# Row softmax of given attention scores, multiplied by values per head

A Trainium2 kernel in Tile, and a series of changes to it. Each change is traced through the code, then its result is given.

The loop over `n0` takes 24 passes of four heads, as `K` = 2 pairs, with two heads sharing the 128 partitions and `R` = 16 score rows per partition. ScalarE writes exponentials as fp16 into eight `p_bufs`, TensorE transposes them into `psT`, VectorE copies them to `pt`, and TensorE multiplies by `vones`, whose extra ones columns give the row sums. VectorE inverts the sums into `seen` and writes `out_bufs`, while SP DMAs load scores for the next pass and values for the pass after it and store results, and GpSimd spreads `v_sb` into `vones`. The framework derives semaphores from tile accesses except where `apart` declares two instructions independent; `queue`, `in_line` and `branch_at` add edges that fix only compile-time order. The exponentials are taken without a row maximum, so `fold` and `judge` check sums and values, and `general` recomputes everything when a partition is out of range.

## The reference

~~~python
import numpy as np
def setup_inputs():
    batch, n_heads, seq, head_dim = 8, 12, 1024, 64
    return {
        "scores": np.random.randn(batch, n_heads, seq, seq).astype(np.float32),
        "v": np.random.randn(batch, n_heads, seq, head_dim).astype(np.float32),
    }
def reference(scores: np.ndarray, v: np.ndarray) -> np.ndarray:
    scores_max = np.max(scores, axis=-1, keepdims=True)
    attn = np.exp(scores - scores_max)
    attn = attn / (np.sum(attn, axis=-1, keepdims=True) + 1e-8)
    return np.matmul(attn, v).astype(np.float32)
import numpy as _np_drawn
_drawn = setup_inputs
def setup_inputs():
    _np_drawn.random.seed(267646402)
    return _drawn()
~~~

## The kernel

This version passes the check below.

~~~python
from contextlib import ExitStack
import concourse.bass as bass
import concourse.tile as tile
from concourse import bass_utils, mybir
from concourse.masks import make_identity
from concourse._compat import with_exitstack
FP32 = mybir.dt.float32
FP16 = mybir.dt.float16
I32 = mybir.dt.int32
EXP = mybir.ActivationFunctionType.Exp
ALU = mybir.AluOpType
X = mybir.AxisListType.X
SUM_MAX = 60000.0
EPS = 1e-8
@with_exitstack
def kernel_body(
    ctx: ExitStack,
    tc: tile.TileContext,
    scores: bass.AP,
    v: bass.AP,
    out: bass.AP,
):
    nc = tc.nc
    P = 128
    B, H, SQ, SK = scores.shape
    Bv, Hv, SKv, D = v.shape
    assert (B, H, SK) == (Bv, Hv, SKv)
    BH = B * H
    assert SQ % P == 0 and SK % P == 0
    C = SK // P
    EB = 2
    G = 3
    LAG = 3
    AHEAD = 4
    Q = P // AHEAD
    S = P // Q
    L = 4
    T = 2
    K = AHEAD // T
    W = P // T
    R = SQ // W
    N = D + 2
    M = T * N - 2
    GROUPS = -(-R // G)
    sc_rows = scores.rearrange("b h (j r) k -> (b h j) r k", j=W).rearrange(
        "(m x) r k -> m x r k", x=P
    )
    v_bh = v.rearrange("b h (i t) d -> (b h i) (t d)", i=Q)
    out_rows = out.rearrange("b h (j r) d -> (b h j) (r d)", j=W)
    const_pool = ctx.enter_context(tc.tile_pool(name="const", bufs=1))
    sb_pool = ctx.enter_context(tc.tile_pool(name="sbpool", bufs=1))
    ps_pool = ctx.enter_context(tc.tile_pool(name="pspool", bufs=1, space=bass.MemoryType.PSUM))
    ident32 = const_pool.tile([P, P], FP32, name="ident32")
    make_identity(nc, ident32)
    ident16 = const_pool.tile([P, P], FP16, name="ident16")
    nc.scalar.copy(out=ident16[:], in_=ident32[:])
    vones = const_pool.tile([P, K, C, T, N], FP16, name="vones")
    nc.gpsimd.memset(vones[:, :, :, :, D:N], 1.0)
    def buffers(pool, count, shape, dtype, name):
        return [pool.tile(shape, dtype, name=f"{name}{k}") for k in range(count)]
    s_bufs = buffers(sb_pool, K, [P, R, SK], FP32, "s_nat")
    v_sb = sb_pool.tile([P, C // L, S, L, D], FP32, name="v_sb")
    p_bufs = buffers(sb_pool, 8, [P, EB, SK], FP16, "p_nat")
    pt_bufs = buffers(sb_pool, 2, [P, EB, SK], FP16, "pt")
    out_bufs = buffers(sb_pool, K, [P, R, D], FP32, "out_sb")
    small_pool = ctx.enter_context(tc.tile_pool(name="small", bufs=1))
    seen = small_pool.tile([P, 1 + K * R + 2], FP32, name="seen")
    nc.gpsimd.memset(seen, 1.0)
    psT_bufs = buffers(ps_pool, 2, [P, EB, SK], FP16, "psT")
    psO_bufs = buffers(ps_pool, 4, [P, 512], FP32, "psO")
    turn = {}
    def take(bufs):
        k = turn.get(id(bufs), 0)
        turn[id(bufs)] = k + 1
        return bufs[k % len(bufs)]
    pending = []
    queued = []
    line = []
    def after(a, b):
        tc.add_manual_dep(
            a.ins,
            b.ins.name,
            mybir.DependencyInfo(mybir.DependencyClass.NoSync, mybir.DependencyReason.DATA),
            reason="order",
        )
    def in_line(op):
        if line:
            after(op, line[-1])
        line.append(op)
    def queue(dma):
        if queued:
            after(dma, queued[-1])
        queued.append(dma)
    def invert(k, st, g):
        rows = min(G, R - g * G)
        psO = st["psO"][g][:, 0 : rows * M].rearrange("p (g m) -> p g m", m=M)
        at = 1 + k * R + g * G
        recip = seen[:, at : at + rows].rearrange("p (g o) -> p g o", o=1)
        nc.vector.reciprocal(out=recip, in_=psO[:, :, D : D + 1])
        return psO, recip
    def normalise(k, st, g):
        psO, recip = invert(k, st, g)
        rows = min(G, R - g * G)
        for t in range(T):
            part = slice(t * W, (t + 1) * W)
            nc.vector.tensor_tensor(
                out=out_bufs[k][part, g * G : g * G + rows, :],
                in0=psO[part, :, t * N : t * N + D],
                in1=recip[part].to_broadcast([W, rows, D]),
                op=ALU.mult,
            )
    def finish(u):
        n0, k, r, pt, st = u
        g, i = r // G, r % G
        for c in range(C):
            product = nc.tensor.matmul(
                out=st["psO"][g][:, i * M : (i + 1) * M],
                lhsT=pt[:, c * P : (c + 1) * P],
                rhs=vones[:, k, c].rearrange("p t n -> p (t n)")[:, 0:M],
                start=(c == 0),
                stop=(c == C - 1),
            )
            in_line(product)
        if i == G - 1 or r == R - 1:
            normalise(k, st, g)
        if r == R - 1 and k < K - 1:
            spread_v(k)
    def store(n0, k):
        to = out_rows.rearrange("(m x) y -> m x y", x=P)[bass.ds((n0 + T * k) // T, 1)]
        to = to.rearrange("o x y -> (o x) y")
        send(nc.sync.dma_start(out=to, in_=out_bufs[k][:].rearrange("x r d -> x (r d)")))
    def send(dma):
        for other in stores:
            apart(dma, other)
            apart(other, dma)
        apart(dma, dma)
        stores.append(dma)
        queue(dma)
    def end():
        cut = (GROUPS - 2) * G
        for a, b in ((0, cut), (cut, R)):
            send(
                nc.sync.dma_start(
                    out=out_rows[(BH - T) * W : BH * W, a * D : b * D],
                    in_=out_bufs[K - 1][:, a:b].rearrange("x r d -> x (r d)"),
                )
            )
    stores = []
    writers, users = {}, {}
    def apart(a, b, reason="stores of two heads are disjoint"):
        tc.declare_no_dep(a.ins, b.ins, across_iterations=True, reason=reason)
    def rewrite(buf, op):
        others = writers.setdefault(buf.name, [])
        for other in others:
            apart(op, other, "readers in between")
            apart(other, op, "readers in between")
        apart(op, op, "readers in between")
        others.append(op)
    def other_bank(tile, bank, op):
        for other in users.setdefault((tile.name, 1 - bank), []):
            apart(op, other, "banks are disjoint")
            apart(other, op, "banks are disjoint")
        users.setdefault((tile.name, bank), []).append(op)
    def load(k, n, parts=(R,), r=0, **cond):
        rows_n = sc_rows[bass.ds(n // T, 1)].rearrange("o x r k -> (o x) r k")
        for rows in parts:
            queue(
                nc.sync.dma_start(
                    out=s_bufs[k][:, r : r + rows, :], in_=rows_n[:, r : r + rows, :], **cond
                )
            )
            r += rows
    def branch_at(op):
        after(op, line[-1])
    def load_first(n0):
        before = queued[-1:]
        n = (n0 + AHEAD) % BH
        with tc.If(n0 < BH - 3 * AHEAD) as cmp:
            load(0, n)
            branch_at(queued[-1])
        with cmp.Else():
            queued[:] = before
            load(0, n, (4, 6, 6), cond=(n0 < BH - AHEAD))
            branch_at(queued[-1])
        line.append(queued[-1])
    def load_v(n, **cond):
        rows = v_bh.rearrange("(m x) y -> m x y", x=P)
        queue(
            nc.sync.dma_start(
                out=v_sb[:].rearrange("x h s l d -> x (h s l d)"),
                in_=rows[bass.ds(n // AHEAD, 1)].rearrange("o x y -> (o x) y"),
                **cond,
            )
        )
    def spread_v(k):
        for t in range(T):
            for s in range(S):
                nc.gpsimd.tensor_copy(
                    out=vones[s * Q : (s + 1) * Q, k, :, t, 0:D].rearrange(
                        "i (h l) d -> i h l d", l=L
                    ),
                    in_=v_sb[(k * T + t) * Q : (k * T + t + 1) * Q, :, s],
                )
    def watch_v():
        junk = p_bufs[0][:].rearrange("p r k -> p (r k)")
        return nc.scalar.activation(
            out=junk,
            in_=v_sb[:].rearrange("p h s l d -> p (h s l d)"),
            func=mybir.ActivationFunctionType.Abs,
            scale=1.0 / SUM_MAX,
            accum_out=seen[:, K * R + 1 : K * R + 2],
        )
    def small(name, dtype=FP32):
        turn[name] = turn.get(name, 0) + 1
        return small_pool.tile([P, 1], dtype, name=f"{name}{turn[name]}")
    count = small_pool.tile([1, 1], I32, name="count")
    right = small("right", FP16)
    def fold():
        n = K * R + 1
        nc.vector.tensor_reduce(out=seen[:, 0:1], in_=seen[:, 0 : n + 1], axis=X, op=ALU.min)
        nc.vector.tensor_reduce(
            out=seen[:, n + 1 : n + 2], in_=seen[:, 1 : n + 2], axis=X, op=ALU.max
        )
    def judge(bank):
        n = K * R + 1
        part = small("part")
        nc.vector.tensor_scalar(
            out=part, in0=seen[:, n + 1 : n + 2], scalar1=1.0, scalar2=None, op0=ALU.is_le
        )
        nc.vector.scalar_tensor_tensor(
            out=right, in0=seen[:, 0:1], scalar=1.0 / SUM_MAX, in1=part, op0=ALU.is_ge, op1=ALU.mult
        )
        cell = bank[0:1, G * M : G * M + 1]
        in_line(
            nc.tensor.matmul(
                out=cell, lhsT=right[:], rhs=vones[:, 0, 0, 0, D : D + 1], start=True, stop=True
            )
        )
        nc.vector.tensor_copy(out=count[:], in_=cell)
    def general():
        s_rows = scores.rearrange("b h (r p) j -> (b h r) p j", p=P)
        v_rows = v.rearrange("b h (c p) d -> (b h) p c d", p=P)
        o_rows = out.rearrange("b h (r p) d -> (b h r) p d", p=P)
        row, p_row, pt = (s_bufs[0][:, r, :] for r in range(3))
        v1 = s_bufs[0][:, 3, 0 : C * (D + 1)].rearrange("p (c m) -> p c m", m=D + 1)
        out_row = s_bufs[0][:, 4, 0:D]
        lift, den = small("lift"), small("den")
        nc.gpsimd.memset(s_bufs[0][:, 3, 0 : C * (D + 1)], 1.0)
        half = SK // 2
        with tc.For_i(0, BH * C, 1, iteration_sync="reg_based") as n:
            nc.scalar.dma_start(out=row, in_=s_rows[bass.ds(n, 1)].rearrange("o p j -> (o p) j"))
            nc.scalar.dma_start(
                out=v1[:, :, 0:D], in_=v_rows[bass.ds(n // C, 1)].rearrange("o p c d -> (o p) c d")
            )
            nc.vector.tensor_reduce(out=lift, in_=row, axis=X, op=ALU.max, negate=True)
            nc.scalar.activation(out=p_row, in_=row, func=EXP, bias=lift[:])
            for c in range(C):
                at = c * P % half
                nc.tensor.transpose(
                    out=psO_bufs[c * P // half][:, at : at + P],
                    in_=p_row[:, c * P : (c + 1) * P],
                    identity=ident32[:],
                )
            for h in range(2):
                nc.scalar.copy(out=pt[:, h * half : (h + 1) * half], in_=psO_bufs[h][:, 0:half])
            for c in range(C):
                nc.tensor.matmul(
                    out=psO_bufs[2][:, 0 : D + 1],
                    lhsT=pt[:, c * P : (c + 1) * P],
                    rhs=v1[:, c, :],
                    start=(c == 0),
                    stop=(c == C - 1),
                )
            nc.scalar.activation(
                out=den, in_=psO_bufs[2][:, D : D + 1], func=mybir.ActivationFunctionType.Copy, bias=EPS
            )
            nc.vector.reciprocal(out=den, in_=den)
            nc.scalar.mul(out_row, psO_bufs[2][:, 0:D], den[:])
            nc.scalar.dma_start(
                out=o_rows[bass.ds(n, 1)].rearrange("o p d -> (o p) d"), in_=out_row
            )
    def last(n0, bank):
        before = queued[-1:]
        k = K - 1
        with tc.If(n0 < BH - AHEAD) as cmp:
            spread_v(k)
            n = (n0 + AHEAD + T * k) % BH
            with tc.If(n0 < BH - 3 * AHEAD) as cmp2:
                queued[:] = before
                load(k, n)
                store(n0, k)
                load_v((n0 + 2 * AHEAD) % BH)
            with cmp2.Else():
                queued[:] = before
                load(k, n, (4, 4, 4))
                store(n0, k)
                load(k, n, (2, 1, 1), 12)
                load_v(BH - AHEAD, cond=(n0 < BH - 2 * AHEAD))
        with cmp.Else():
            queued[:] = before
            end()
            judge(bank)
    def heads(n0):
        for k in range(K):
            st = dict(psO=[take(psO_bufs) for g in range(GROUPS)])
            for r in range(R):
                late = k == K - 1 and r >= R // 2
                if r % EB == 0:
                    p_nat, psT2, pt2 = take(p_bufs), take(psT_bufs), take(pt_bufs)
                    rows = 1 if late else EB
                    for g in range(0, EB, rows):
                        exp = nc.scalar.activation(
                            out=p_nat[:, g : g + rows, :].rearrange(
                                "p r (x v) -> p x r v", v=Q * L
                            ),
                            in_=s_bufs[k][:, r + g : r + g + rows, :].rearrange(
                                "p r (i x l) -> p x (r i) l", i=Q, l=L
                            ),
                            func=EXP,
                        )
                        rewrite(p_nat, exp)
                p_row = p_nat[:, r % EB, :].rearrange("p (h q l) -> p h l q", q=P, l=L)
                psT, pt = psT2[:, r % EB, :], pt2[:, r % EB, :]
                for c in range(C):
                    turned = nc.tensor.transpose(
                        out=psT[:, c * P : (c + 1) * P],
                        in_=p_row[:, c // L, c % L, :],
                        identity=ident16[:],
                    )
                    in_line(turned)
                    other_bank(psT2, r % EB, turned)
                if late:
                    copy = nc.vector.tensor_copy(out=pt, in_=psT)
                    rewrite(pt2, copy)
                    other_bank(psT2, r % EB, copy)
                elif r % EB == EB - 1:
                    copy = nc.vector.tensor_copy(out=pt2[:], in_=psT2[:])
                    rewrite(pt2, copy)
                if r == 6 and k == K - 1:
                    load_first(n0)
                    store(n0, 0)
                if r == 13 and k == K - 1:
                    with tc.If(n0 < BH - AHEAD):
                        watch = watch_v()
                        branch_at(watch)
                    line.append(watch)
                pending.append((n0, k, r, pt, st))
                while len(pending) > (LAG - 1 if late and r >= R - EB else LAG):
                    finish(pending.pop(0))
        while pending:
            finish(pending.pop(0))
        fold()
        last(n0, st["psO"][-1])
    assert BH % AHEAD == 0 and BH >= 3 * AHEAD and SK == Q * S * C and K == 2
    load_v(0)
    for k in range(K):
        load(k, T * k, (R // 2, R // 2) if k == 0 else (R,))
    for k in range(K):
        spread_v(k)
    watch_v()
    load_v(AHEAD)
    with tc.For_i(
        0, BH, AHEAD, iteration_sync="reg_based"
    ) as n0:
        queued.clear()
        line.clear()
        heads(n0)
    good = nc.values_load(
        count[:], min_val=0, max_val=P,
        skip_runtime_bounds_check_because="a count of partitions, which is compared and no address",
    )
    with tc.If(good < P, preferred_fallthrough_block=False):
        general()
_INS = ['scores', 'v']
_OUTS = [((8, 12, 1024, 64), 'float32')]
def kernel(**inputs):
    import numpy as _np
    import concourse.bacc as _bacc
    import concourse.tile as _tile
    from concourse import mybir as _mybir
    from concourse.bass_utils import run_bass_kernel_spmd as _run
    nc = _bacc.Bacc("TRN2", target_bir_lowering=False, num_devices=1)
    arrays, args = {}, []
    for name in _INS:
        a = _np.ascontiguousarray(inputs[name])
        if a.dtype.kind in "iu":
            a = a.astype(_np.int64)
        arrays[f"in_{name}_dram"] = a
        args.append(nc.dram_tensor(f"in_{name}_dram", a.shape, _mybir.dt.from_np(a.dtype), kind="ExternalInput").ap())
    for i, (shape, dtype) in enumerate(_OUTS):
        dt = _mybir.dt.from_np(_np.dtype(dtype))
        args.append(nc.dram_tensor(f"out_{i}_dram", shape, dt, kind="ExternalOutput").ap())
    with _tile.TileContext(nc) as tc:
        kernel_body(tc, *args)
    r = _run(nc, [arrays], core_ids=[0])
    got = tuple(r.results[0][f"out_{i}_dram"] for i in range(len(_OUTS)))
    return got[0]
~~~

## The check

Each version is built for the chip and then run in the instruction-level simulator with its race detector on. The run must end, and the outputs must be finite and agree with the reference within bounds. A version can fail by a data race (a PSUM bank conflict among them), a semaphore race, a deadlock, NaN or inf, wrong values, a read of memory that it has not written, or a refusal by the build. The simulator fills memory that was never written with NaN and refuses most reads of bytes that still belong to an earlier tile. Tile gives a tile its slot at its first write; tiles of one tag take their slots in the order in which the code first writes them, while other ready work may be reordered; a deadlock over slots is found when the kernel is built.

## Change 1, to the kernel above

~~~diff
--- before.py
+++ after.py
@@ -170,8 +170,8 @@
                 )
             )
             r += rows
-    def branch_at(op):
-        after(op, line[-1])
+    def branch_at(dma):
+        after(dma, line[-1])
     def load_first(n0):
         before = queued[-1:]
         n = (n0 + AHEAD) % BH
@@ -189,7 +189,6 @@
             nc.sync.dma_start(
                 out=v_sb[:].rearrange("x h s l d -> x (h s l d)"),
                 in_=rows[bass.ds(n // AHEAD, 1)].rearrange("o x y -> (o x) y"),
-                **cond,
             )
         )
     def spread_v(k):
~~~

The change drops `**cond` from the `dma_start` in `load_v`, so the copy runs whenever its branch is reached, and renames the parameter of `branch_at`. Two things are to be checked: whether the extra `load_v(BH - AHEAD)` at `n0 == BH - 2 * AHEAD` is ordered after the reads of `v_sb` and leaves what later readers need, and whether every call of `branch_at` matches its renamed parameter.

`load_v(BH - AHEAD, cond=(n0 < BH - 2 * AHEAD))` stands under `cmp2.Else()` in `last`, which is reached at `n0` = 84 and 88. At 84 the condition held already, so the new copy is the one at 88. In that pass `finish` traces `spread_v(0)`, `heads` traces `watch_v()` at `r == 13`, and `last` traces `spread_v(k)`, all ahead of the copy. They are plain reads of `v_sb`, so the framework makes the DMA wait for GpSimd and ScalarE. The copy takes block 92 // 4 = 23 of 24, heads 92 to 95, which the pass at 84 put there, so the bytes stay equal. At 92 `spread_v(0)` waits for the copy and fills columns `0:D` of `vones[:, 0]` after the products of `k` = 0; `judge` reads column `D`, which holds ones.

`branch_at(dma)` is called as `branch_at(queued[-1])` twice and as `branch_at(watch)` once, all by position, and its body uses `dma`. The `cond=` keyword still binds, since the signature of `load_v` keeps `**cond`.

Verdict: it passes the check.

Result: the version passed the check.

## Change 2, to the kernel above

~~~diff
--- before.py
+++ after.py
@@ -214,9 +214,10 @@
         turn[name] = turn.get(name, 0) + 1
         return small_pool.tile([P, 1], dtype, name=f"{name}{turn[name]}")
     count = small_pool.tile([1, 1], I32, name="count")
-    right = small("right", FP16)
+    most, fits, right = small("most"), small("fits"), small("right", FP16)
+    nc.gpsimd.memset(fits, 1.0)
     def fold():
-        n = K * R + 1
+        n = K * R
         nc.vector.tensor_reduce(out=seen[:, 0:1], in_=seen[:, 0 : n + 1], axis=X, op=ALU.min)
         nc.vector.tensor_reduce(
             out=seen[:, n + 1 : n + 2], in_=seen[:, 1 : n + 2], axis=X, op=ALU.max
~~~

The change adds the tiles `most` and `fits`, fills `fits` with ones, and sets `n` in `fold` to `K * R` while `judge` keeps `K * R + 1`. Two things are to be checked: whether the columns of `seen` that `judge` reads are written and give the right `count`, and whether `fold`'s write to the column that `watch_v` accumulates into is ordered with `watch_v` and leaves valid values.

`judge` keeps `n = K * R + 1` = 33, so it reads columns 34 and 0 of `seen`. With `n` = 32, `fold` writes column 0 as the minimum of columns 0 to 32, and column 33 as the maximum of columns 1 to 33. Column 34 keeps the 1.0 of `nc.gpsimd.memset(seen, 1.0)`, and `ALU.is_le` against 1.0 gives 1 in every partition. Column 0 starts at 1.0 and takes in the 32 reciprocals of each pass. A row sum of 1024 exponentials of standard normals lies near 1690, so a reciprocal lies near 5.9e-4, above 1/60000 = 1.7e-5. All 128 partitions count, and `good < P` is false.

Column 33 is written by `watch_v` on ScalarE at `r == 13`, then read and written by the second reduce of `fold` on VectorE. Both accesses are visible to the framework, which orders the reduce after `watch_v` and the next pass's `watch_v` after the reduce. The column holds a memset, accumulated or folded value at each read. `fits` gets its memset, and `most` needs a slot only at a first write.

Verdict: it passes the check.

Result: the version passed the check.

## Change 3, on top of change 1

~~~diff
--- before.py
+++ after.py
@@ -183,7 +183,14 @@
             load(0, n, (4, 6, 6), cond=(n0 < BH - AHEAD))
             branch_at(queued[-1])
         line.append(queued[-1])
-    def load_v(n, **cond):
+    def load_early(n0):
+        before = queued[-1:]
+        with tc.If(n0 == BH - 2 * AHEAD):
+            load(K - 1, BH - T, (4, 4))
+            branch_at(queued[-1])
+        line.append(queued[-1])
+        queued[:] = before
+    def load_v(n):
         rows = v_bh.rearrange("(m x) y -> m x y", x=P)
         queue(
             nc.sync.dma_start(
@@ -202,13 +209,14 @@
                 )
     def watch_v():
         junk = p_bufs[0][:].rearrange("p r k -> p (r k)")
-        return nc.scalar.activation(
+        op = nc.scalar.activation(
             out=junk,
             in_=v_sb[:].rearrange("p h s l d -> p (h s l d)"),
             func=mybir.ActivationFunctionType.Abs,
             scale=1.0 / SUM_MAX,
             accum_out=seen[:, K * R + 1 : K * R + 2],
         )
+        rewrite(p_bufs[0], op)
     def small(name, dtype=FP32):
         turn[name] = turn.get(name, 0) + 1
         return small_pool.tile([P, 1], dtype, name=f"{name}{turn[name]}")
@@ -283,18 +291,23 @@
         k = K - 1
         with tc.If(n0 < BH - AHEAD) as cmp:
             spread_v(k)
-            n = (n0 + AHEAD + T * k) % BH
-            with tc.If(n0 < BH - 3 * AHEAD) as cmp2:
-                queued[:] = before
-                load(k, n)
-                store(n0, k)
-                load_v((n0 + 2 * AHEAD) % BH)
+            watch_v()
+            with tc.If(n0 < BH - 2 * AHEAD) as cmp2:
+                with tc.If(n0 < BH - 3 * AHEAD) as cmp3:
+                    queued[:] = before
+                    load(k, (n0 + (AHEAD + T * k)) % BH)
+                    store(n0, k)
+                    load_v((n0 + 2 * AHEAD) % BH)
+                with cmp3.Else():
+                    queued[:] = before
+                    load(k, BH - 2 * AHEAD + T * k, (R // 2, R // 2))
+                    store(BH - 3 * AHEAD, k)
+                    load_v(BH - AHEAD)
             with cmp2.Else():
                 queued[:] = before
-                load(k, n, (4, 4, 4))
-                store(n0, k)
-                load(k, n, (2, 1, 1), 12)
-                load_v(BH - AHEAD, cond=(n0 < BH - 2 * AHEAD))
+                load(k, BH - T, (3,), 8)
+                store(BH - 2 * AHEAD, k)
+                load(k, BH - T, (2, 1, 1, 1), 11)
         with cmp.Else():
             queued[:] = before
             end()
@@ -339,10 +352,7 @@
                     load_first(n0)
                     store(n0, 0)
                 if r == 13 and k == K - 1:
-                    with tc.If(n0 < BH - AHEAD):
-                        watch = watch_v()
-                        branch_at(watch)
-                    line.append(watch)
+                    load_early(n0)
                 pending.append((n0, k, r, pt, st))
                 while len(pending) > (LAG - 1 if late and r >= R - EB else LAG):
                     finish(pending.pop(0))
~~~

The change adds `load_early` for one pass, moves `watch_v` into `last` with its write of `p_bufs[0]` registered through `rewrite`, and splits the loads by pass. Two things are to be checked: whether `watch_v`'s write of `p_bufs[0]` stays ordered against the `exp` writes that `rewrite` declares independent, and whether the partial loads fill all `R` rows of `s_bufs[1]` from the right heads after their last readers.

For `n0` < 92 `last` now calls `watch_v()`, whose activation fills all 2048 elements per partition of `p_bufs[0]` as `junk`. `rewrite(p_bufs[0], op)` declares this write independent of every exp registered for that buffer, with the reason `"readers in between"`. For two exps the reason holds: transposes read the first result, and the second exp waits for those transposes. After `junk`, the next access of the buffer is the exp of `k` = 0, `r` = 0 in the next pass, again a write. That exp waits for the transposes of `k` = 1, `r` = 0, which precede `watch_v`, and for its scores; neither wait covers the Abs write. Both sit in ScalarE's queue, yet the Trainium skill, "ScalarE: Activation LUTs", states that back-to-back activations overlap.

The loads hold. At 88 `load_early` brings rows 0 to 7 of heads 94 and 95, and `last` brings 8 to 10, 11 and 12, 13, 14 and 15. At 84 two halves bring heads 90 and 91. All follow the exps that read those rows.

The exp at `n0` = 4 therefore writes `p_bufs[0]` unordered against the `watch_v` at `n0` = 0.

Verdict: it fails with a data race.

Result: the version failed with a data race.

~~~text
RaceCondition: Single-core race (core 0)
WRITE(p_nat0_76) without proper synchronization with prior op WRITE(p_nat0_76) which is Activation instruction #23, but this WRITE is only synchronized with Activation instructions through #22.
Prior Instruction I-751 : ACT Activation wait:S[DMAHW4_49]>=16 out=[dt.float16@p_nat0_76_set:[[2048, 128], [1, 2048]], dt.float32@seen_91_set+33:[[35, 128], [1, 1]]] in=[dt.float32@v_sb_75_set:[[2048, 128], [1, 2048]], 0, 0.000016666666666666667, 0] func=ActivationFunctionType.Abs  update:S[Activation_I-123_own]++1
Current Instruction I-135 : ACT Activation wait:S[DMAHW1_49]>=16 out=[dt.float16@p_nat0_76_set:[[2048, 128], [128, 8], [1024, 2], [1, 128]]] in=[dt.float32@s_nat0_73_set:[[16384, 128], [4, 8], [32, 64], [1, 4]], 0, 1, 0] func=ActivationFunctionType.Exp  update:S[Activation_I-123_own]++1
~~~

## Change 4, to the kernel above

~~~diff
--- before.py
+++ after.py
@@ -189,7 +189,6 @@
             nc.sync.dma_start(
                 out=v_sb[:].rearrange("x h s l d -> x (h s l d)"),
                 in_=rows[bass.ds(n // AHEAD, 1)].rearrange("o x y -> (o x) y"),
-                **cond,
             )
         )
     def spread_v(k):
~~~

The change removes `**cond` from the `dma_start` in `load_v`, which still accepts a `cond` argument but no longer passes it on. Two things are to be checked: whether the copy into `v_sb` at `n0 == BH - 2 * AHEAD` waits for the reads by `spread_v` and `watch_v`, and whether every read of `v_sb` in the final pass is harmless to `vones` and `out`.

At `n0` = 88 the `DMA` in `load_v` writes all 128 partitions of `v_sb`. Its readers in that pass come earlier in the trace: `spread_v(0)` from `finish` reads partitions 0 to 63, `watch_v()` at `r == 13` reads all, and `spread_v(k)` at the head of `last` reads 64 to 127. None of these is handed to `apart`, so the tracked write after read puts semaphore waits on the GpSimd copies and on the ScalarE activation in front of the DMA. The `queue` edge adds only its place behind the score loads.

The final pass is `n0` = 92. There `with tc.If(n0 < BH - AHEAD)` skips `watch_v()` and the `spread_v(k)` of `last`, so `spread_v(0)` in `finish` is the read that remains, and it waits for the copy. `v_sb` then holds heads 92 to 95, the block that the pass at 84 had already loaded. The GpSimd write to `vones[:, 0]` follows the eight products of `r` = 15, the last ones of `k` = 0. `judge` uses `vones[:, 0, 0, 0, D : D + 1]`, the ones column, so `out` and `count` keep their values.

Verdict: it passes the check.

Result: the version passed the check.

## Change 5, on top of change 1

~~~diff
--- before.py
+++ after.py
@@ -183,12 +183,20 @@
             load(0, n, (4, 6, 6), cond=(n0 < BH - AHEAD))
             branch_at(queued[-1])
         line.append(queued[-1])
+    def load_early(n0):
+        before = queued[-1:]
+        with tc.If(n0 >= BH - 3 * AHEAD):
+            load(K - 1, (n0 + AHEAD + T) % BH, (4, 4), cond=(n0 < BH - AHEAD))
+            branch_at(queued[-1])
+        line.append(queued[-1])
+        queued[:] = before
     def load_v(n, **cond):
         rows = v_bh.rearrange("(m x) y -> m x y", x=P)
         queue(
             nc.sync.dma_start(
                 out=v_sb[:].rearrange("x h s l d -> x (h s l d)"),
                 in_=rows[bass.ds(n // AHEAD, 1)].rearrange("o x y -> (o x) y"),
+                **cond,
             )
         )
     def spread_v(k):
@@ -202,7 +210,7 @@
                 )
     def watch_v():
         junk = p_bufs[0][:].rearrange("p r k -> p (r k)")
-        return nc.scalar.activation(
+        nc.scalar.activation(
             out=junk,
             in_=v_sb[:].rearrange("p h s l d -> p (h s l d)"),
             func=mybir.ActivationFunctionType.Abs,
@@ -283,6 +291,7 @@
         k = K - 1
         with tc.If(n0 < BH - AHEAD) as cmp:
             spread_v(k)
+            watch_v()
             n = (n0 + AHEAD + T * k) % BH
             with tc.If(n0 < BH - 3 * AHEAD) as cmp2:
                 queued[:] = before
@@ -291,9 +300,9 @@
                 load_v((n0 + 2 * AHEAD) % BH)
             with cmp2.Else():
                 queued[:] = before
-                load(k, n, (4, 4, 4))
+                load(k, n, (3,), 8)
                 store(n0, k)
-                load(k, n, (2, 1, 1), 12)
+                load(k, n, (2, 1, 1, 1), 11)
                 load_v(BH - AHEAD, cond=(n0 < BH - 2 * AHEAD))
         with cmp.Else():
             queued[:] = before
@@ -339,10 +348,7 @@
                     load_first(n0)
                     store(n0, 0)
                 if r == 13 and k == K - 1:
-                    with tc.If(n0 < BH - AHEAD):
-                        watch = watch_v()
-                        branch_at(watch)
-                    line.append(watch)
+                    load_early(n0)
                 pending.append((n0, k, r, pt, st))
                 while len(pending) > (LAG - 1 if late and r >= R - EB else LAG):
                     finish(pending.pop(0))
~~~

The change adds `load_early`, which loads eight rows of `s_bufs[1]` ahead in the late passes, restores `**cond` in `load_v`, and moves `watch_v` into `last`. Two things are to be checked: whether `load_early` and `last` together fill every row of `s_bufs[1]` from one pair of heads after its readers, and whether `watch_v` reads each `v_sb` before `load_v` replaces it and reaches a later `fold`.

`load_early` is reached at `r == 13` of `k` = 1 and enters its branch at `n0` = 84, 88 and 92. Its two parts fill rows 0 to 7 of `s_bufs[1]` from heads `n0 + 6` and `n0 + 7`, that is 90 or 94 and its partner; at 92 the `cond` is false. The exps that read those rows are traced at `r` = 0, 2, 4 and 6, so the framework makes the DMAs wait for ScalarE. In `last`, 84 and 88 take rows 8 to 10, then 11 and 12, 13, 14 and 15, from `n = (n0 + AHEAD + T * k) % BH`, the same pair. Eight and eight make 16. Passes below 84 load all 16 rows in one DMA.

`watch_v()` in `last` follows `spread_v(k)` and precedes every `load_v` of the branch, so the copy waits for its read of heads `n0 + 4` to `n0 + 7`. `fold()` runs ahead of `last`, so each sum in column 33 meets the next pass's `fold`. The call before the loop covers heads 0 to 3, and the pass at 88 covers 92 to 95 for the `fold` at 92. The write of `p_bufs[0]` stays tracked against the exps.

Verdict: it passes the check.

Result: the version passed the check.

## Change 6, to the kernel above

~~~diff
--- before.py
+++ after.py
@@ -125,6 +125,7 @@
             normalise(k, st, g)
         if r == R - 1 and k < K - 1:
             spread_v(k)
+            store(n0, k)
     def store(n0, k):
         to = out_rows.rearrange("(m x) y -> m x y", x=P)[bass.ds((n0 + T * k) // T, 1)]
         to = to.rearrange("o x y -> (o x) y")
~~~

The change adds a `store(n0, k)` in `finish` after the last row of the first head pair, while `heads` keeps its `store(n0, 0)`. Two things are to be checked: whether the two stores of `out_bufs[0]` write disjoint parts of `out`, as `send` declares through `apart`, and whether the new store's place in `queued` lets it follow `normalise` without blocking the DMAs behind it.

`LAG` is 3, so `finish` handles `k` = 0, `r` = 15 when the row `r` = 2 of `k` = 1 has been appended, and it now calls `store(n0, 0)`. At `r == 6` of `k` = 1, `heads` calls `store(n0, 0)` again. Both select `bass.ds((n0 + T * k) // T, 1)` with `k` = 0, so both write the same 128 rows of 1024 floats in `out`. `send` runs `apart(dma, other)` and `apart(other, dma)` over all stores, on the claim that stores of two heads are disjoint, which removes the write-after-write wait. What remains is the `queue` edge, a compile-time order. The Trainium skill, "DMA: Bandwidth & Descriptors", states that descriptors of one queue start in order while a later one can finish writing before an earlier one.

The new store's place holds: `queued.clear()` opens the pass, the store comes after `normalise` of group 5, and it waits for VectorE writes whose products are already in `line`, so `load_first` behind it closes no circle.

Both DMAs carry the same bytes of `out_bufs[0]`, so a chip would leave `out` intact; the race detector sees two unordered writes of one region.

Verdict: it fails with a data race.

Result: the version failed with a data race.

~~~text
RaceCondition: Single-core race (core 0)
WRITE(out_0_dram) without proper synchronization with prior op WRITE(out_0_dram) that updates DMAHW0_I-123_own to 48, but this WRITE only waited on DMAHW0_I-123_own >= 32. Both are SDMA packets (numbered per (queue, engine) ring, over the whole run, in the order their producers registered them): prior is packets on HWDGE queue of SP (qSPDynamicHW) engines 0,1,2,3,4,5,6,7,8,9,10,11,12,13,14,15 (#5 on engine 0); current is packets on HWDGE queue of SP (qSPDynamicHW) engines 0,1,2,3,4,5,6,7,8,9,10,11,12,13,14,15 (#7 on engine 0): same ring (engine 0), but no packet from #5 up to (not including) # [cut]
[cut]
~~~

## Change 7, on top of change 5

~~~diff
--- before.py
+++ after.py
@@ -291,7 +291,6 @@
         k = K - 1
         with tc.If(n0 < BH - AHEAD) as cmp:
             spread_v(k)
-            watch_v()
             n = (n0 + AHEAD + T * k) % BH
             with tc.If(n0 < BH - 3 * AHEAD) as cmp2:
                 queued[:] = before
~~~

The change removes the call of `watch_v` in `last`, leaving only the call ahead of the loop. Two things are to be checked: whether column `K * R + 1` of `seen` still holds a written value with which `judge` gives the right `count` for these inputs, and whether `load_v` still waits for both `spread_v` reads of `v_sb` without `watch_v` in between.

Column 33 of `seen` is set to 1.0 by the memset and then written by the `watch_v()` that stands before the loop, over heads 0 to 3. Each partition sums 2048 values of |v| / 60000; with a mean of 0.8 that is 1634 / 60000, about 0.027. Every `fold` rereads this same value: it is above 1/60000, so column 0 stays in bounds with the reciprocals, and below 1.0, so column 34 keeps its 1.0. `judge` gets 1 from both comparisons in all 128 partitions, and `good < P` is false. The values of later heads are standard normals, which fp16 in `vones` holds without overflow.

`v_sb` is read twice in each pass below 92: `spread_v(0)` in `finish` takes partitions 0 to 63, and `spread_v(k)` in `last` takes 64 to 127. Both are GpSimd copies traced before `load_v` in either branch, and `apart` touches neither, so the DMA waits for their completion. The next pass's `spread_v(0)` reads after the DMA's write. The copies before the loop likewise come ahead of `load_v(AHEAD)`.

Verdict: it passes the check.

Result: the version passed the check.
